# A change to a kernel

A Trainium2 kernel in raw Bass. Each change is traced through the code before it is run; then its result is given, and at the end why.

## The inputs

From the reference program:

~~~python
D_MODEL = 1024
BATCH = 1
SEQ = 1024
DEPTH = 2
GRID_W = 64
CTX_LEN = 256
HEAD_DIM = 64
BRANCH_W = D_MODEL // 2
MIX_W = 2 * BRANCH_W
NA_HEADS = BRANCH_W // HEAD_DIM
NA_WIN_ROWS = 8
NA_WIN_COLS = 16
GQA_HEADS = BRANCH_W // HEAD_DIM
GQA_KV_HEADS = 2
GQA_GROUP = GQA_HEADS // GQA_KV_HEADS
GQA_KV_W = GQA_KV_HEADS * HEAD_DIM
ROPE_THETA = 10000.0
ROPE_FREQS = HEAD_DIM // 4
Q_BLOCK = 128
RWKV_HEADS = BRANCH_W // HEAD_DIM
DECAY_LORA = 32
ICLR_LORA = 32
HY_WIDTH = BRANCH_W
HY_ORDER = 2
HY_POS_BANDS = 16
HY_POS_DIM = 1 + 2 * HY_POS_BANDS
HY_FILTER_HIDDEN = 64
HY_DECAY_TARGET = 1e-2
HY_FAST_DECAY_PCT = 0.3
HY_SLOW_DECAY_PCT = 1.5
NORM_EPS = 1e-6
RWKV_GN_EPS = 64e-5
N_ATTN_LAYERS = (DEPTH + 1) // 2
N_REC_LAYERS = DEPTH // 2
ATTN_SPLITS = (BRANCH_W, BRANCH_W, BRANCH_W, BRANCH_W, BRANCH_W, GQA_KV_W, GQA_KV_W, BRANCH_W)
ATTN_IN = 6 * BRANCH_W + 2 * GQA_KV_W
RWKV_SHIFT_W = 3 * BRANCH_W + 2 * DECAY_LORA + 2 * ICLR_LORA
DEPTH_2 = 1
CHUNK = 128
def setup_inputs(seed=0):
    out = dict(first_inputs(seed))
    for name, value in second_inputs(seed + 1).items():
        if name != "x":
            out[name + "_2"] = value
    return out
def setup_inputs(seed=0):
    import zlib
    import numpy as np
    out = dict(_drawn_inputs(seed))
    spreads = {}
    factors = {'gqa_q_gain': 6.051,
     'gqa_k_gain': 5.809,
     'rwkv_w_up': 3.58,
     'rwkv_gn_w': 4.69,
     'rwkv_gn_b': 3.771}
    for name, (base, spread) in spreads.items():
        noise = np.random.default_rng([zlib.crc32(name.encode()), seed]).standard_normal(out[name].shape)
        drawn = base * np.exp(spread * noise) if base else spread * noise
        out[name] = jnp.asarray(drawn.astype(out[name].dtype))
    for name, factor in factors.items():
        out[name] = (out[name] * factor).astype(out[name].dtype)
    return out
~~~

## The kernel

This version passes the check below. Parts that the changes do not touch are left out, as marked.

~~~python
from contextlib import ExitStack
import numpy as np
# ... lines 3 to 8 stand in the diff
P = 128
D = 1024
KT = D // P
LAT = 1024
CTX = 256
TOK = LAT + CTX
LT = LAT // P
# ... lines 16 to 22 left out
FF = 2816
NORM_EPS = 1e-6
class Linked:
    def __init__(self, eng, sem):
        self.eng, self.sem, self.n = eng, sem, 0
    def __call__(self, ins):
# ... lines 29 to 34 stand in the diff
    def __enter__(self):
        return self
    def sb(self, name, shape, dt=F32, side="left"):
        return self.stack.enter_context(self.nc.sbuf_tensor(f"{self.name}_{name}", shape, dt, side=side))
    def ps(self, name, shape=(P, 512), dt=F32):
        return self.stack.enter_context(self.nc.psum_tensor(f"{self.name}_{name}", list(shape), dt))
    def sem(self, name):
        s = self.stack.enter_context(self.nc.semaphore(f"{self.name}_{name}"))
        self.sems.append(s)
        return s
# ... lines 45 to 54 left out
def adaln_stage(nc, ap, pre, keep):
    name = "ada" + pre
    with Stage(nc, name) as st:
# ... lines 58 to 66 left out
        w_in, small_in, silu, spread, cols_mm, gate_mm, dve_seq = (st.sem(n) for n in (
# ... lines 68 to 70 left out
        with nc.Block() as block:
# ... lines 72 to 81 left out
            def _(act):
                act.wait_ge(small_in, 80)
                nc.scalar.activation(sc[:, :, :], cc[:, :, :], ACT.Silu).then_inc(silu, 1)
# ... lines 85 to 102 left out
            def _(dve):
# ... lines 104 to 114 left out
                dve.wait_ge(gate_mm, 1)
                for v in range(2):
# ... lines 117 to 122 stand in the diff
    with Stage(nc, name) as st:
        x = [st.sb(f"x{p}", [P, D]) for p in range(2)]
        y = [st.sb(f"y{p}", [P, D]) for p in range(2)] if y_of else None
# ... lines 126 to 131 stand in the diff
        loaded = [st.sem(f"loaded{p}") for p in range(2)]
# ... lines 133 to 138 stand in the diff
                rms_of.append((p, "y"))
            if z_row is not None:
# ... lines 141 to 147 left out
                def _(sp):
                    sp.dma_start(row[:, :], rowsrc.partition_broadcast(P)).then_inc(row_in, 16)
                    sp.wait_ge(row_in, 16)
        with nc.Fori(lo, hi) as i:
            with nc.Block() as block:
# ... lines 153 to 165 left out
                def _(act):
                    for n, (p, what) in enumerate(rms_of):
                        src = y[p] if what == "y" else x[p]
                        act.wait_ge(loaded[p], nload)
                        act.wait_ge(z_ready, n + 1)
                        nc.scalar.activation(sq[:, :], src[:, :], ACT.Square, accum_out=ss[:, n:n + 1]).then_inc(ss_ready, 1)
                        act.wait_ge(ms_ready, n + 1)
                        nc.scalar.activation(rs[:, n:n + 1], ss[:, n:n + 1], ACT.Sqrt).then_inc(rt_ready, 1)
                        if what == "n":
                            for b in range(2):
# ... lines 176 to 184 stand in the diff
                        for p in range(2):
                            pe.wait_ge(xn_ready, p + 1)
                            for b in range(2):
# ... lines 188 to 190 left out
                                mm.then_inc(trans, 1)
                @block.vector
                def _(dve):
# ... lines 194 to 200 left out
                    for p in range(2):
# ... lines 202 to 220 left out
                        if xT is not None:
                            dve.sem_inc(z_ready, 1)
                            rstd(n)
                            dve.tensor_scalar(t[p][:, :], x[p][:, :], rs[:, n:n + 1], None, ALU.mult).then_inc(xn_ready, 1)
                            n += 1
            st.clear()
# ... lines 227 to 260 stand in the diff
            def _(pe):
                for r in range(R):
# ... lines 263 to 295 stand in the diff
    with Stage(nc, f"prep{lo}") as st:
# ... lines 297 to 301 left out
        gain = st.sb("gain", [P, NH, HD])
# ... lines 303 to 305 left out
        pt = [st.ps(f"pt{i}") for i in range(8)]
        loaded = [st.sem(f"loaded{p}") for p in range(2)]
        gains_in, ss_ready, ms_ready, rt_ready, roped, trans, evac_a, evac_v, stored, dve_seq = (st.sem(n) for n in (
# ... lines 309 to 311 left out
            def _(sp):
                sp.dma_start(gq[:, 0, :], ap["gqa_q_gain"][0].partition_broadcast(P)).then_inc(gains_in, 16)
                sp.dma_start(gq[:, 1, :], ap["gqa_k_gain"][0].partition_broadcast(P)).then_inc(gains_in, 16)
            @block.vector
            def _(dve):
                link = Linked(dve, dve_seq)
                dve.wait_ge(gains_in, 32)
                link(dve.tensor_scalar(gain[:, 0:8, :], gq[:, 0:1, :].to_broadcast([P, 8, HD]), HD ** -0.5, None, ALU.mult))
                link(dve.tensor_copy(gain[:, 8:10, :], gq[:, 1:2, :].to_broadcast([P, 2, HD])))
# ... lines 321 to 408 left out
        pt = [st.ps(f"pt{i}") for i in range(3)]
# ... lines 410 to 421 left out
        scored, maxed, probs, trans, turned, summed, normed, stored, dve_seq, bias_ready = (st.sem(n) for n in (
            "scored", "maxed", "probs", "trans", "turned", "summed", "normed", "stored", "dve_seq", "bias_ready"))
# ... lines 424 to 426 left out
            tl = units[x]["tiles"]
            groups.append([list(range(g, min(g + 4, len(tl)))) for g in range(0, len(tl), 4)])
        first = [0]
# ... lines 430 to 447 left out
                def _(sp):
                    loads(sp, idx, bufs, loaded)
                    sp.wait_ge(normed, len(work))
                    o_out(sp, idx, o, stored)
                if window is not None:
                    @block.gpsimd
                    def _(pool):
                        for s in range(2):
                            pool.wait_ge(loaded[s], NLOAD[s])
                            for c, off in enumerate((8, 6, 4, 2, 0)):
                                pool.tensor_tensor(bias[s][:, c, :], table[s][:, off * HD:off * HD + 640], mask[:, c, :], ALU.add).then_inc(bias_ready, 1)
# ... lines 459 to 494 left out
                                mm = pe.matmul(po[w % 2][:, 0:HD], probT[w % 2][:, t, :], v[ks][:, u["tiles"][t], :],
                                               start=(t == 0), stop=(t == len(u["tiles"]) - 1))
# ... lines 497 to 566 left out
        zeroed, filled, stored = (st.sem(n) for n in ("zeroed", "filled", "stored"))
        with nc.Block() as block:
            @block.vector
            def _(dve):
                dve.memset(pad[:, :, :], 0.0).then_inc(zeroed, 1)
# ... lines 572 to 579 left out
def na_stage(nc, ap, ident, U, QT, REP, O):
# ... lines 581 to 598 left out
    ov = O[:, 0:HW].rearrange("(x p) (j s d) -> j p x s d", p=P, s=2, d=HD)
# ... lines 600 to 604 left out
def gqa_stage(nc, ap, ident, U, QT, O):
# ... lines 606 to 616 left out
    ov = O[:, HW:2 * HW].rearrange("(x p) (g j s d) -> g j p x s d", p=P, j=2, s=2, d=HD)
# ... lines 618 to 644 left out
def gated_stage(nc, name, ident, tiles, xT, o_of, gates_of):
    with Stage(nc, name) as st:
        o = [st.sb(f"o{p}", [P, D]) for p in range(2)]
# ... lines 648 to 654 stand in the diff
                def _(sp):
                    for p in range(2):
                        sp.dma_start(g[p][:, 0:HW], gates_of(0)(i, p)).then_inc(loaded[p], 16)
                        sp.dma_start(g[p][:, HW:D], gates_of(1)(i, p)).then_inc(loaded[p], 16)
                        sp.dma_start(o[p][:, :], o_of(i, p)).then_inc(loaded[p], 16)
                @block.scalar
                def _(act):
                    for p in range(2):
                        act.wait_ge(loaded[p], 48)
# ... lines 664 to 670 stand in the diff
                    for p in range(2):
                        dve.wait_ge(silu, p + 1)
# ... lines 673 to 681 stand in the diff
                        pe.wait_ge(gated, p + 1)
                        for b in range(2):
                            for k in range(4):
                                mm = pe.transpose(pt[2 * p + b][:, k * P:(k + 1) * P], o[p][:, (4 * b + k) * P:(4 * b + k + 1) * P], ident[:, :])
                            mm.then_inc(trans, 1)
# ... lines 687 to 689 left out
RW = 1664
# ... lines 691 to 697 left out
        zeroed, stored = st.sem("zeroed"), st.sem("stored")
        with nc.Block() as block:
            @block.vector
            def _(dve):
                dve.memset(z[:, :], 0.0).then_inc(zeroed, 1)
            @block.sync
            def _(sp):
                sp.wait_ge(zeroed, 1)
                for r in PAD_ROWS:
                    sp.dma_start(U2[r:r + 1, :], z[:, :]).then_inc(stored, 16)
                sp.wait_ge(stored, 48)
def rwkv_feature_stage(nc, ap, ident, U2, FE, segments):
    with Stage(nc, "feat") as st:
# ... lines 711 to 723 left out
        pt = st.ps("pt")
# ... lines 725 to 731 left out
            def _(dve):
                dve.memset(wup[:, :, :], 0.0).then_inc(zeroed, 1)
# ... lines 734 to 746 left out
        for tiles, row0, out0 in segments:
# ... lines 748 to 1045 left out
                                    dve.tensor_tensor(q4[d][HALF[b], x, :, HALF[b]], F[d][c][HALF[b], fld, :, :], ex[d][HALF[b], ee, :, :], ALU.mult).then_inc(s["scaled"], 1)
# ... lines 1047 to 1116 left out
        const_in, stored = st.sem("const_in"), st.sem("stored")
        loaded = [st.sem(f"loaded{p}") for p in range(2)]
        done = [st.sem(f"done{p}") for p in range(2)]
        seq = [st.sem(f"seq{p}") for p in range(2)]
        with nc.Block() as block:
            @block.sync
            def _(sp):
                for a in range(3):
                    sp.dma_start(taps[:, a, :], ap["hy_short"][0, a].partition_broadcast(P)).then_inc(const_in, 16)
                sp.wait_ge(const_in, 48)
# ... lines 1127 to 1150 left out
                def _(dve):
                    conv(dve, 0)
                @block.gpsimd
                def _(pool):
                    conv(pool, 1)
            st.clear()
def hyena_stage(nc, ap, HX, O):
    with Stage(nc, "hy") as st:
        z = st.sb("z", [P, LT, HW])
        with Stage(nc, "hyp") as sr:
# ... lines 1161 to 1165 left out
            KS = st.sb("KS", [P, 2, 8, HW])
            YS = st.sb("YS", [P, 2, 8, HW])
# ... lines 1168 to 1192 left out
        small_in, set_, hid_mm, reduced, sine, taps_mm, taps_out, squared, sums, root, seq, z_in, nyq = (sf.sem(n) for n in names)
# ... lines 1194 to 1301 left out
        ks = ss.sb("ks", [P, 2, HW])
# ... lines 1303 to 1305 left out
        k_mm, k_out, z_mm, z_out, seq = (ss.sem(n) for n in ("k_mm", "k_out", "z_mm", "z_out", "seq"))
# ... lines 1307 to 1323 left out
                def _(sp):
                    for b in range(2):
                        sp.dma_start(Fm[b][:, :, :, :], ap["dft"].rearrange("(n q) p t r f -> n q p t r f", q=2)[jj, b]).then_inc(f_in[b], 16)
# ... lines 1327 to 1343 left out
                def _(act):
                    for b in range(2):
                        for r in range(2):
                            act.wait_ge(z_mm, 2 * b + r + 1)
                            nc.scalar.copy(zs[b][:, r, :], bank[3 * r + 2][:, :]).then_inc(z_out, 1)
# ... lines 1349 to 1368 left out
                def _(sp):
                    for b in range(2):
                        sp.dma_start(Fm[b][:, :, :, :], ap["dft"].rearrange("(n q) p t r f -> n q p t r f", q=2)[jj, b]).then_inc(f_in[b], 16)
# ... lines 1372 to 1380 left out
                def _(act):
                    for b in range(2):
                        for r in range(2):
                            act.wait_ge(z_mm, 2 * b + r + 1)
                            nc.scalar.copy(zs[b][:, r, :], bank[2 * b + r][:, :]).then_inc(z_out, 1)
# ... lines 1386 to 1401 left out
        G = [st.sb(f"G{b}", [P, 16, P]) for b in range(2)]
# ... lines 1403 to 1405 left out
        acc = [st.ps(f"acc{b}") for b in range(2)]
        skip_in = st.sem("skip_in")
        g_in = [st.sem(f"g_in{b}") for b in range(2)]
        mm_done, out, stored, seq = (st.sem(n) for n in ("mm_done", "out", "stored", "seq"))
        with nc.Block() as block:
            @block.sync
            def _(sp):
                sp.dma_start(skip[:, :], ap["hy_skip"][0, order].partition_broadcast(P)).then_inc(skip_in, 16)
                sp.wait_ge(skip_in, 16)
# ... lines 1415 to 1475 left out
        const_in, ms_ready, rt_ready, centred, squared, done, stored = (st.sem(n) for n in (
            "const_in", "ms_ready", "rt_ready", "centred", "squared", "done", "stored"))
        loaded = [st.sem(f"loaded{p}") for p in range(2)]
        bonus_in = [st.sem(f"bonus_in{p}") for p in range(2)]
        seq, pseq = st.sem("seq"), st.sem("pseq")
        with nc.Block() as block:
            @block.sync
            def _(sp):
                sp.dma_start(cst[:, 0, :], ap["rwkv_gn_w"][0].partition_broadcast(P)).then_inc(const_in, 16)
                sp.dma_start(cst[:, 1, :], ap["rwkv_gn_b"][0].partition_broadcast(P)).then_inc(const_in, 16)
                sp.dma_start(cst[:, 2, :], ap["rwkv_r_k"][0].rearrange("h d -> (h d)").partition_broadcast(P)).then_inc(const_in, 16)
                sp.wait_ge(const_in, 48)
# ... lines 1488 to 1552 left out
        loaded, x_ready, exped, lns, lf, mm_done, seq = (st.sem(n) for n in ("loaded", "x_ready", "exped", "lns", "lf", "mm_done", "seq"))
        with nc.Block() as block:
            @block.sync
            def _(sp):
                sp.dma_start(f[:, :, :], U3[:, 2560:2568].rearrange("(n p) h -> p n h", p=P)).then_inc(loaded, 16)
                sp.dma_start(b[:, :], ap["b_forget_2"][0].partition_broadcast(P)).then_inc(loaded, 16)
                sp.dma_start(tri[:, :], ap["tri128"]).then_inc(loaded, 16)
            @block.scalar
            def _(act):
                act.wait_ge(x_ready, 1)
                nc.scalar.activation(g[:, :, :], g[:, :, :], ACT.Exp).then_inc(exped, 1)
                act.wait_ge(exped, 1)
                nc.scalar.activation(g[:, :, :], g[:, :, :], ACT.Ln, bias=1.0).then_inc(lns, 1)
# ... lines 1566 to 1593 left out
        pt = [st.ps(f"pt{i}") for i in range(8)]
        loaded = [st.sem(f"loaded{p}") for p in range(2)]
        filled = [st.sem(f"filled{p}") for p in range(2)]
        trans, evac, stored = (st.sem(n) for n in ("trans", "evac", "stored"))
# ... lines 1598 to 1625 left out
                def _(act):
                    for p in range(2):
                        for g in (0, 2):
                            act.wait_ge(trans, 4 * p + g + 1)
                            nc.scalar.copy(tb[:, 4 * g:4 * g + 4, p * P:(p + 1) * P], pt[4 * p + g][0:KF, :].rearrange("p (b t) -> p b t", t=P)).then_inc(evac_a, 1)
# ... lines 1631 to 1650 left out
    ov = O[:, HW:D].rearrange("(x p) (j s d) -> j p x s d", p=P, s=2, d=HD)
# ... lines 1652 to 1669 left out
        pt = [st.ps(f"pt{i}") for i in range(3)]
        pm = [st.ps(f"pm{i}") for i in range(2)]
        const_in, trans, gelu, centred, squared, ms_ready, rt_ready, v_ready, mixed, done, stored, seq = (st.sem(n) for n in (
            "const_in", "trans", "gelu", "centred", "squared", "ms_ready", "rt_ready", "v_ready", "mixed", "done", "stored", "seq"))
# ... lines 1674 to 1683 left out
            def _(pe):
                pe.wait_ge(const_in, 80)
                for g in range(HEADS):
                    pe.transpose(pt[g // 4][:, (g % 4) * P:(g % 4 + 1) * P], ws[:, g, :], ident[:, :])
                pe.transpose(pt[2][:, 0:HEADS], bs[:, :], ident[0:HEADS, 0:HEADS]).then_inc(trans, 1)
# ... lines 1689 to 1748 left out
def merge_stage(nc, ident, O, xT, gain):
    with Stage(nc, "merge") as st:
        x = [st.sb(f"x{p}", [P, D]) for p in range(2)]
        sq = st.sb("sq", [P, D])
        ss = st.sb("ss", [P, 4])
# ... lines 1754 to 1760 stand in the diff
                def _(sp):
                    for p in range(2):
                        sp.dma_start(x[p][:, :], rows(O[0:LAT], True)[i, p]).then_inc(loaded[p], 16)
                @block.scalar
                def _(act):
                    for p in range(2):
                        act.wait_ge(loaded[p], 16)
                        for h in range(2):
                            nc.scalar.activation(sq[:, h * HW:(h + 1) * HW], x[p][:, h * HW:(h + 1) * HW], ACT.Square,
                                                 accum_out=ss[:, 2 * p + h:2 * p + h + 1]).then_inc(ss_ready, 1)
                        if p == 0:
                            act.wait_ge(ss_ready, 2)
                    act.wait_ge(ms_ready, 1)
                    nc.scalar.activation(rs[:, :], ss[:, :], ACT.Sqrt).then_inc(rt_ready, 1)
# ... lines 1775 to 1782 stand in the diff
                    dve.wait_ge(ss_ready, 4)
                    dve.tensor_scalar(ss[:, :], ss[:, :], 1.0 / HW, NORM_EPS, ALU.mult, ALU.add).then_inc(ms_ready, 1)
                    dve.wait_ge(rt_ready, 1)
# ... lines 1786 to 1790 left out
                def _(pe):
                    for n in range(4):
                        pe.wait_ge(scaled, n + 1)
                        for k in range(4):
                            mm = pe.transpose(pt[n][:, k * P:(k + 1) * P], x[n // 2][:, (4 * (n % 2) + k) * P:(4 * (n % 2) + k + 1) * P], ident[:, :])
# ... lines 1796 to 1854 stand in the diff
    ov = out[:, n0:n0 + n].rearrange("r (j b n) -> j b r n", b=2, n=wn)
    gemm_stage(nc, name, xT, kt, mt, lambda j, b: wv[j, b], n // (2 * wn), wn,
               lambda j, b, m: ov[j, b][row_of(m):row_of(m) + P, :])
def build(nc, ap, out, scratch, part="ab"):
# ... lines 1859 to 1866 left out
    YS = [scratch(f"YS{d}", (LAT, HW)) for d in range(2)]
# ... lines 1868 to 1876 left out
    Y4 = scratch("Y4", (LAT, D))
    x, ctx = ap["x"][0], ap["ctx"][0]
    def pair(dram, first=0):
        v = rows(dram, True)
        return lambda i, p: v[i + (-first), p] if first else v[i, p]
    with Stage(nc, "main") as st:
# ... lines 1883 to 1886 left out
        with nc.Block() as block:
            @block.sync
            def _(sp):
                sp.dma_start(ident[:, :], ap["ident"]).then_inc(const_in, 16)
                for g, (src, lo, hi) in enumerate((("pre_mix_gain_2", 0, 8), ("pre_ffn_gain_2", 0, 8), ("out_norm_a_gain_2", 0, 4), ("out_norm_b_gain_2", 4, 8))):
                    to = {0: 0, 1: 2, 2: 1, 3: 1}[g]
                    sp.dma_start(gains[:, to, lo:hi], cols(ap[src][0]), allow_slow_non_contiguous=True).then_inc(const_in, 16)
                sp.wait_ge(const_in, 80)
        for pre in ("attn", "rec"):
            mods[pre] = (st.sb(f"modA_{pre}", [P, 2, KT]), st.sb(f"modB_{pre}", [P, 2, KT]), st.sb(f"gate_{pre}", [P, 2, D]))
# ... lines 1897 to 1903 stand in the diff
        window_table_stage(nc, ap, REP)
        attn_prep_stage(nc, ap, ident, U1, QT, (0, 5), 0, 0)
# ... lines 1906 to 1917 stand in the diff
            gemm(nc, "g3", xT, KT, LT + CT, ap["rec_w_in"][0], U2, 0, RW, 416, place)
            gemm(nc, "g4", xT, KT, LT, ap["rec_w_in"][0], U2, RW, REC_IN - RW, 320, place)
# ... lines 1920 to 1923 left out
        hyena_conv3_stage(nc, ap, U2, HX)
# ... lines 1925 to 1935 stand in the diff
            csum = s3.sb("csum", [P, LT, HEADS])
            forget_stage(nc, ap, U3, csum)
            fox_prep_stage(nc, ident, U3, csum, QF)
# ... lines 1939 to 1954 stand in the diff
    feats, window, dft, idft, alt = hyena_constants()
# ... lines 1956 to 1981 left out
~~~

## The check

Each version is built for the chip and then run in the instruction-level simulator with its race detector on. The run must end, and the outputs must be finite and agree with the reference within bounds. A version can fail by a data race, a semaphore race, a deadlock, NaN or inf, wrong values, a read of memory that it has not written, or a refusal by the build. The simulator fills memory that was never written with NaN and refuses most reads of bytes that still belong to an earlier tile.

## Change 1, to the kernel above

~~~diff
--- before.py
+++ after.py
@@ -3,6 +3,7 @@
 import concourse.bass as bass
 from concourse import mybir
 F32 = mybir.dt.float32
+F32R = mybir.dt.float32r
 ACT = mybir.ActivationFunctionType
 ALU = mybir.AluOpType
 AX = mybir.AxisListType
@@ -29,6 +30,10 @@
         self.n += 1
         ins.then_inc(self.sem, 1)
         self.eng.wait_ge(self.sem, self.n)
+def high(eng, to, src):
+    return eng.tensor_copy(to, src)
+def low(eng, to, src, hi):
+    return eng.tensor_tensor(to, src, hi.bitcast(F32), ALU.subtract)
 class Stage:
     def __init__(self, nc, name):
         self.nc, self.name, self.stack, self.sems, self.n = nc, name, ExitStack(), [], 0
@@ -117,6 +122,18 @@
                     for h in range(2):
                         s = slice(512 * h, 512 * h + 512)
                         link(dve.tensor_tensor(gate[:, v, s], pg[2 * v + h][:, :], brow[:, s], ALU.add))
+def split_blocks(nc, pool, xT, xf, i, evac, split):
+    n = 0
+    for p in range(2):
+        to = bass.ds(i * 2 * P + p * P, P)
+        for b in range(2):
+            ks = slice(4 * b, 4 * b + 4)
+            pool.wait_ge(evac, 8 * p + 4 * b + 4)
+            high(pool, xT[0][:, ks, to], xf[:, p, ks, :]).then_inc(split, 1)
+            n += 1
+            pool.wait_ge(split, n)
+            low(pool, xT[1][:, ks, to], xf[:, p, ks, :], xT[0][:, ks, to]).then_inc(split, 1)
+            n += 1
 def norm_stage(nc, name, ident, tiles, xT, x_of, y_of=None, gate=None, y_row=None, z_row=None, z_out=None,
                modA=None, modB=None):
     lo, hi = tiles
@@ -126,6 +143,7 @@
         sq = st.sb("sq", [P, D])
         t = [st.sb(f"t{p}", [P, D]) for p in range(2)]
         row = st.sb("row", [P, D])
+        xf = st.sb("xf", [P, 2, KT, P]) if xT else None
         ss = st.sb("ss", [P, 8])
         rs = st.sb("rs", [P, 8])
         pt = [st.ps(f"pt{i}") for i in range(4)]
@@ -133,6 +151,7 @@
         row_in = st.sem("row_in")
         z_ready, ss_ready, ms_ready, rt_ready, xn_ready, trans, evac, stored, dve_seq, zz = (st.sem(n) for n in (
             "z_ready", "ss_ready", "ms_ready", "rt_ready", "xn_ready", "trans", "evac", "stored", "dve_seq", "zz"))
+        split = st.sem("split")
         rms_of = []
         for p in range(2):
             if y_row is not None:
@@ -176,9 +195,13 @@
                                 act.wait_ge(trans, 2 * p + b + 1)
                                 for k in range(4 * b, 4 * b + 4, 1):
                                     nc.scalar.activation(
-                                        xT[:, k, bass.ds(i * 2 * P + p * P, P)], pt[2 * p + b][:, (k % 4) * P:(k % 4 + 1) * P],
+                                        xf[:, p, k, :], pt[2 * p + b][:, (k % 4) * P:(k % 4 + 1) * P],
                                         ACT.Identity, scale=modA[:, k:k + 1],
                                         bias=(modB[:, k:k + 1] if modB is not None else 0.0)).then_inc(evac, 1)
+                if xT is not None:
+                    @block.gpsimd
+                    def _(pool):
+                        split_blocks(nc, pool, xT, xf, i, evac, split)
                 @block.tensor
                 def _(pe):
                     if xT is not None:
@@ -227,34 +250,38 @@
 def gemm_stage(nc, name, xT, kt, mt, w_of, nb, wn, out_of):
     R = 4 if mt % 4 == 0 else 5
     per = mt // R
+    G = 4
+    kg = kt // G
     with Stage(nc, name) as st:
-        w = [st.sb(f"w{b}", [P, kt, wn]) for b in range(2)]
+        w = st.sb("w", [P, kt, wn])
+        wh = [st.sb(f"wh{b}", [P, kt, wn], F32R) for b in range(2)]
+        wl = [st.sb(f"wl{b}", [P, kt, wn], F32R) for b in range(2)]
         o = [st.sb(f"o{r}", [P, wn]) for r in range(R)]
         acc = [st.ps(f"acc{r}") for r in range(R)]
-        w_in = [st.sem(f"w_in{b}") for b in range(2)]
+        w_in, high_out, low_out = st.sem("w_in"), st.sem("high_out"), st.sem("low_out")
         summed = [st.sem(f"summed{r}") for r in range(R)]
         emptied = [st.sem(f"emptied{r}") for r in range(R)]
         stored = [st.sem(f"stored{r}") for r in range(R)]
         with nc.Block() as block:
             @block.sync
             def _(sp):
-                for b in range(2):
-                    sp.dma_start(w[b][:, :, :], w_of(0, b)).then_inc(w_in[b], 16)
+                sp.dma_start(w[:, :, :], w_of(0, 0)).then_inc(w_in, 16)
                 for r in range(R):
                     sp.sem_inc(stored[r], 16)
-                def stores(j, b):
+                def block_of(j, b, following):
+                    if following is not None:
+                        sp.wait_ge(low_out, (j * 2 + b) * G + G)
+                        sp.dma_start(w[:, :, :], w_of(*following)).then_inc(w_in, 16)
                     for m in range(mt):
                         r = m % R
                         sp.wait_ge(emptied[r], (j * 2 + b) * per + m // R + 2)
                         sp.dma_start(out_of(j, b, m), o[r][:, :]).then_inc(stored[r], 16)
                 if nb > 1:
                     with sp.Fori(0, nb - 1) as j:
-                        for b in range(2):
-                            stores(j, b)
-                            sp.wait_ge(summed[R - 1], (j * 2 + b) * per + per)
-                            sp.dma_start(w[b][:, :, :], w_of(j + 1, b)).then_inc(w_in[b], 16)
-                for b in range(2):
-                    stores(nb - 1, b)
+                        block_of(j, 0, (j, 1))
+                        block_of(j, 1, (j + 1, 0))
+                block_of(nb - 1, 0, (nb - 1, 1))
+                block_of(nb - 1, 1, None)
                 for r in range(R):
                     sp.wait_ge(stored[r], 16 * (2 * nb * per + 1))
             @block.tensor
@@ -263,33 +290,55 @@
                     pe.sem_inc(emptied[r], 1)
                 with pe.Fori(0, nb) as j:
                     for b in range(2):
-                        pe.wait_ge(w_in[b], j * 16 + 16)
                         for m in range(mt):
                             r = m % R
                             pe.wait_ge(emptied[r], (j * 2 + b) * per + m // R + 1)
                             for k in range(kt):
-                                mm = pe.matmul(acc[r][:, 0:wn], xT[:, k, m * P:(m + 1) * P], w[b][:, k, :],
-                                               start=(k == 0), stop=(k == kt - 1))
+                                if m == 0 and k % kg == 0:
+                                    pe.wait_ge(low_out, (j * 2 + b) * G + k // kg + 1)
+                                for n, (x, v) in enumerate(((0, wh), (0, wl), (1, wh))):
+                                    mm = pe.matmul(acc[r][:, 0:wn], xT[x][:, k, m * P:(m + 1) * P], v[b][:, k, :],
+                                                   start=(k == 0 and n == 0), stop=(k == kt - 1 and n == 2))
                             mm.then_inc(summed[r], 1)
-            def copies(eng, odd):
-                with eng.Fori(0, nb) as j:
-                    for b in range(2):
-                        for m in range(mt):
-                            r = m % R
-                            if m % 2 != odd:
-                                continue
-                            eng.wait_ge(summed[r], (j * 2 + b) * per + m // R + 1)
-                            eng.wait_ge(stored[r], (j * 2 + b) * per * 16 + m // R * 16 + 16)
-                            if odd:
-                                nc.scalar.copy(o[r][:, :], acc[r][:, 0:wn]).then_inc(emptied[r], 1)
-                            else:
-                                nc.vector.tensor_copy(o[r][:, :], acc[r][:, 0:wn]).then_inc(emptied[r], 1)
+            def evacuate(eng, j, b, m):
+                r = m % R
+                eng.wait_ge(summed[r], (j * 2 + b) * per + m // R + 1)
+                eng.wait_ge(stored[r], (j * 2 + b) * per * 16 + m // R * 16 + 16)
+            def program(eng, odd, evac, split):
+                split(0, 0)
+                def block_of(j, b, following):
+                    mine = [m for m in range(mt) if m % 2 == odd]
+                    for n, m in enumerate(mine):
+                        evacuate(eng, j, b, m)
+                        evac(j, b, m)
+                        if n == 1 and following is not None:
+                            split(*following)
+                if nb > 1:
+                    with eng.Fori(0, nb - 1) as j:
+                        block_of(j, 0, (j, 1))
+                        block_of(j, 1, (j + 1, 0))
+                block_of(nb - 1, 0, (nb - 1, 1))
+                block_of(nb - 1, 1, None)
             @block.scalar
             def _(act):
-                copies(act, 1)
+                def split(j, b):
+                    act.wait_ge(w_in, (j * 2 + b) * 16 + 16)
+                    for g in range(G):
+                        ks = slice(g * kg, (g + 1) * kg)
+                        nc.scalar.copy(wh[b][:, ks, :], w[:, ks, :]).then_inc(high_out, 1)
+                def evac(j, b, m):
+                    nc.scalar.copy(o[m % R][:, :], acc[m % R][:, 0:wn]).then_inc(emptied[m % R], 1)
+                program(act, 1, evac, split)
             @block.vector
             def _(dve):
-                copies(dve, 0)
+                def split(j, b):
+                    for g in range(G):
+                        ks = slice(g * kg, (g + 1) * kg)
+                        dve.wait_ge(high_out, (j * 2 + b) * G + g + 1)
+                        low(dve, wl[b][:, ks, :], w[:, ks, :], wh[b][:, ks, :]).then_inc(low_out, 1)
+                def evac(j, b, m):
+                    dve.tensor_copy(o[m % R][:, :], acc[m % R][:, 0:wn]).then_inc(emptied[m % R], 1)
+                program(dve, 0, evac, split)
 def attn_prep_stage(nc, ap, ident, U, QT, pairs, rope_rows, row0):
     NH = 10
     lo, hi = pairs
@@ -648,7 +697,7 @@
         g = [st.sb(f"g{p}", [P, D]) for p in range(2)]
         pt = [st.ps(f"pt{i}") for i in range(4)]
         loaded = [st.sem(f"loaded{p}") for p in range(2)]
-        silu, gated, trans, evac = (st.sem(n) for n in ("silu", "gated", "trans", "evac"))
+        silu, gated, trans, evac, split = (st.sem(n) for n in ("silu", "gated", "trans", "evac", "split"))
         with nc.Fori(*tiles) as i:
             with nc.Block() as block:
                 @block.sync
@@ -664,7 +713,7 @@
                         nc.scalar.activation(g[p][:, :], g[p][:, :], ACT.Silu).then_inc(silu, 1)
                     for p in range(2):
                         act.wait_ge(trans, 2 * p + 1)
-                        nc.scalar.copy(xT[:, 0:4, bass.ds(i * 2 * P + p * P, P)],
+                        nc.scalar.copy(xT[0][:, 0:4, bass.ds(i * 2 * P + p * P, P)],
                                        pt[2 * p][:, :].rearrange("p (b t) -> p b t", t=P)).then_inc(evac, 1)
                 @block.vector
                 def _(dve):
@@ -673,9 +722,16 @@
                         dve.wait_ge(loaded[p], 48)
                         dve.tensor_tensor(o[p][:, :], o[p][:, :], g[p][:, :], ALU.mult).then_inc(gated, 1)
                     for p in range(2):
+                        to = bass.ds(i * 2 * P + p * P, P)
                         dve.wait_ge(trans, 2 * p + 2)
-                        dve.tensor_copy(xT[:, 4:8, bass.ds(i * 2 * P + p * P, P)],
-                                        pt[2 * p + 1][:, :].rearrange("p (b t) -> p b t", t=P)).then_inc(evac, 1)
+                        high(dve, xT[0][:, 4:8, to], pt[2 * p + 1][:, :].rearrange("p (b t) -> p b t", t=P)).then_inc(split, 1)
+                        for b in range(2):
+                            if b:
+                                dve.wait_ge(split, p + 1)
+                            else:
+                                dve.wait_ge(evac, p + 1)
+                            low(dve, xT[1][:, 4 * b:4 * b + 4, to], pt[2 * p + b][:, :].rearrange("p (b t) -> p b t", t=P),
+                                xT[0][:, 4 * b:4 * b + 4, to])
                 @block.tensor
                 def _(pe):
                     for p in range(2):
@@ -1754,7 +1810,8 @@
         rs = st.sb("rs", [P, 4])
         pt = [st.ps(f"pt{i}") for i in range(4)]
         loaded = [st.sem(f"loaded{p}") for p in range(2)]
-        ss_ready, ms_ready, rt_ready, scaled, trans, evac, seq = (st.sem(n) for n in ("ss_ready", "ms_ready", "rt_ready", "scaled", "trans", "evac", "seq"))
+        ss_ready, ms_ready, rt_ready, scaled, trans, evac, split, seq = (st.sem(n) for n in ("ss_ready", "ms_ready", "rt_ready", "scaled", "trans", "evac", "split", "seq"))
+        xf = st.sb("xf", [P, 2, KT, P])
         with nc.Fori(0, LT // 2) as i:
             with nc.Block() as block:
                 @block.sync
@@ -1775,8 +1832,11 @@
                     for n in range(4):
                         act.wait_ge(trans, n + 1)
                         for k in range(4 * (n % 2), 4 * (n % 2) + 4):
-                            nc.scalar.activation(xT[:, k, bass.ds(i * 2 * P + (n // 2) * P, P)], pt[n][:, (k % 4) * P:(k % 4 + 1) * P],
-                                                 ACT.Copy if False else ACT.Identity, scale=gain[:, k:k + 1]).then_inc(evac, 1)
+                            nc.scalar.activation(xf[:, n // 2, k, :], pt[n][:, (k % 4) * P:(k % 4 + 1) * P],
+                                                 ACT.Identity, scale=gain[:, k:k + 1]).then_inc(evac, 1)
+                @block.gpsimd
+                def _(pool):
+                    split_blocks(nc, pool, xT, xf, i, evac, split)
                 @block.vector
                 def _(dve):
                     link = Linked(dve, seq)
@@ -1796,59 +1856,182 @@
                         mm.then_inc(trans, 1)
             st.clear()
 def ffn_in_stage(nc, ap, xT, hT):
-    NF_T = FF // P
+    turns = FF // P // 2
     wv = ap["w_ffn_in_2"][0].rearrange("(k p) (u j b n) -> j b u p k n", p=P, u=2, b=2, n=P)
     with Stage(nc, "ffi") as st:
-        w = [st.sb(f"w{b}", [P, 2, KT, P]) for b in range(2)]
-        g = [st.sb(f"g{b}", [P, LAT]) for b in range(2)]
+        w = [st.sb(f"w{u}", [P, KT, P]) for u in range(2)]
+        wh = [st.sb(f"wh{u}", [P, KT, P], F32R) for u in range(2)]
+        wl = [st.sb(f"wl{u}", [P, KT, P], F32R) for u in range(2)]
+        g = st.sb("g", [P, LAT])
         acc = [[st.ps(f"acc{b}{i}") for i in range(4)] for b in range(2)]
-        w_in = [st.sem(f"w_in{b}") for b in range(2)]
-        summed = [st.sem(f"summed{b}") for b in range(2)]
-        silu = [st.sem(f"silu{b}") for b in range(2)]
-        done = [st.sem(f"done{b}") for b in range(2)]
-        turns = NF_T // 2
+        w_in, high_out, low_out, summed = ([st.sem(f"{n}{u}") for u in range(2)] for n in ("w_in", "high_out", "low_out", "summed"))
+        silu, done = st.sem("silu"), st.sem("done")
+        def tiles(eng, tile):
+            with eng.Fori(0, turns - 1) as j:
+                tile(j * 2, 0, (j, 1))
+                tile(j * 2 + 1, 1, (j + 1, 0))
+            tile(2 * turns - 2, 0, (turns - 1, 1))
+            tile(2 * turns - 1, 1, None)
         with nc.Block() as block:
             @block.sync
             def _(sp):
-                for b in range(2):
-                    for u in range(2):
-                        sp.dma_start(w[b][:, u, :, :], wv[0, b, u]).then_inc(w_in[b], 16)
-                with sp.Fori(0, turns - 1) as j:
-                    for b in range(2):
-                        sp.wait_ge(summed[b], j * 2 + 2)
+                for u in range(2):
+                    sp.dma_start(w[u][:, :, :], wv[0, 0, u]).then_inc(w_in[u], 16)
+                def tile(t, b, following):
+                    if following is not None:
                         for u in range(2):
-                            sp.dma_start(w[b][:, u, :, :], wv[j + 1, b, u]).then_inc(w_in[b], 16)
+                            sp.wait_ge(low_out[u], t + 1)
+                            sp.dma_start(w[u][:, :, :], wv[following[0], following[1], u]).then_inc(w_in[u], 16)
+                tiles(sp, tile)
             @block.tensor
             def _(pe):
-                for b in range(2):
-                    pe.sem_inc(done[b], 1)
-                with pe.Fori(0, turns) as j:
-                    for b in range(2):
-                        pe.wait_ge(w_in[b], j * 32 + 32)
-                        pe.wait_ge(done[b], j + 1)
-                        for u in range(2):
-                            for h in range(2):
-                                for k in range(KT):
-                                    mm = pe.matmul(acc[b][2 * u + h][:, :], w[b][:, u, k, :], xT[:, k, h * 512:(h + 1) * 512], start=(k == 0), stop=(k == KT - 1))
-                            mm.then_inc(summed[b], 1)
+                pe.sem_inc(done, 2)
+                def tile(t, b, following):
+                    pe.wait_ge(done, t + 1)
+                    for u in range(2):
+                        pe.wait_ge(low_out[u], t + 1)
+                        for h in range(2):
+                            for k in range(KT):
+                                for n, (v, x) in enumerate(((wh, 0), (wh, 1), (wl, 0))):
+                                    mm = pe.matmul(acc[b][2 * u + h][:, :], v[u][:, k, :], xT[x][:, k, h * 512:(h + 1) * 512],
+                                                   start=(k == 0 and n == 0), stop=(k == KT - 1 and n == 2))
+                        mm.then_inc(summed[u], 1)
+                tiles(pe, tile)
             @block.scalar
             def _(act):
-                with act.Fori(0, turns) as j:
-                    for b in range(2):
-                        act.wait_ge(summed[b], j * 2 + 1)
-                        act.wait_ge(done[b], j + 1)
-                        for h in range(2):
-                            nc.scalar.activation(g[b][:, h * 512:(h + 1) * 512], acc[b][h][:, :], ACT.Silu).then_inc(silu[b], 1)
+                def split(t, u):
+                    act.wait_ge(w_in[u], t * 16 + 16)
+                    nc.scalar.copy(wh[u][:, :, :], w[u][:, :, :]).then_inc(high_out[u], 1)
+                for u in range(2):
+                    split(0, u)
+                def tile(t, b, following):
+                    act.wait_ge(summed[0], t + 1)
+                    if following is not None:
+                        split(t + 1, 0)
+                    act.wait_ge(done, t + 2)
+                    for h in range(2):
+                        nc.scalar.activation(g[:, h * 512:(h + 1) * 512], acc[b][h][:, :], ACT.Silu).then_inc(silu, 1)
+                    if following is not None:
+                        act.wait_ge(summed[1], t + 1)
+                        split(t + 1, 1)
+                tiles(act, tile)
             @block.vector
             def _(dve):
-                with dve.Fori(0, turns) as j:
-                    for b in range(2):
-                        dve.wait_ge(summed[b], j * 2 + 2)
-                        dve.wait_ge(silu[b], j * 2 + 2)
-                        for h in range(2):
-                            ins = dve.tensor_tensor(hT[:, bass.ds(j * 2 + b, 1), h * 512:(h + 1) * 512], g[b][:, h * 512:(h + 1) * 512].unsqueeze(1),
-                                                    acc[b][2 + h][:, :].unsqueeze(1), ALU.mult)
-                        ins.then_inc(done[b], 1)
+                def split(t, u):
+                    dve.wait_ge(high_out[u], t + 1)
+                    low(dve, wl[u][:, :, :], w[u][:, :, :], wh[u][:, :, :]).then_inc(low_out[u], 1)
+                for u in range(2):
+                    split(0, u)
+                def tile(t, b, following):
+                    if following is not None:
+                        split(t + 1, 0)
+                    dve.wait_ge(summed[1], t + 1)
+                    if following is not None:
+                        split(t + 1, 1)
+                    dve.wait_ge(silu, t * 2 + 2)
+                    for h in range(2):
+                        ins = dve.tensor_tensor(hT[:, bass.ds(t, 1), h * 512:(h + 1) * 512], g[:, h * 512:(h + 1) * 512].unsqueeze(1),
+                                                acc[b][2 + h][:, :].unsqueeze(1), ALU.mult)
+                    ins.then_inc(done, 1)
+                tiles(dve, tile)
+def ffn_out_stage(nc, w, hT, out):
+    kt = FF // P
+    wv = w.rearrange("(k p) (h n) -> h k p n", p=P, n=512)
+    ov = out.rearrange("(m p) (h n) -> h m p n", p=P, n=512)
+    with Stage(nc, "g8") as st:
+        wr = [st.sb(f"wr{s}", [P, 512]) for s in range(2)]
+        wh = [st.sb(f"wh{s}", [P, 512], F32R) for s in range(2)]
+        wl = [st.sb(f"wl{s}", [P, 512], F32R) for s in range(2)]
+        hh = [st.sb(f"hh{s}", [P, LAT], F32R) for s in range(2)]
+        hl = [st.sb(f"hl{s}", [P, LAT], F32R) for s in range(2)]
+        o = [st.sb(f"o{r}", [P, 512]) for r in range(LT)]
+        acc = [st.ps(f"acc{r}") for r in range(LT)]
+        w_in = [st.sem(f"w_in{s}") for s in range(2)]
+        h_high, h_low, w_high, w_low, step_done, summed, emptied_a, emptied_v, stored = (st.sem(n) for n in (
+            "h_high", "h_low", "w_high", "w_low", "step_done", "summed", "emptied_a", "emptied_v", "stored"))
+        def steps(eng, half, step):
+            step(half * kt, 0, 0, "first")
+            step(half * kt + 1, 1, 1, "")
+            with eng.Fori(1, kt // 2 - 1) as j:
+                for s in range(2):
+                    step(j * 2 + (half * kt + s), j * 2 + s, s, "")
+            step(half * kt + kt - 2, kt - 2, 0, "")
+            step(half * kt + kt - 1, kt - 1, 1, "last")
+        with nc.Block() as block:
+            @block.sync
+            def _(sp):
+                for s in range(2):
+                    sp.dma_start(wr[s][:, :], wv[0, s]).then_inc(w_in[s], 16)
+                for half in range(2):
+                    with sp.Fori(0, kt // 2 - 1) as j:
+                        for s in range(2):
+                            sp.wait_ge(w_low, j * 2 + (half * kt + s + 1))
+                            sp.dma_start(wr[s][:, :], wv[half, j * 2 + (2 + s)]).then_inc(w_in[s], 16)
+                    if half == 0:
+                        for s in range(2):
+                            sp.wait_ge(w_low, kt - 2 + s + 1)
+                            sp.dma_start(wr[s][:, :], wv[1, s]).then_inc(w_in[s], 16)
+                    for m in range(LT):
+                        sp.wait_ge(emptied_a if m % 2 else emptied_v, half * LT // 2 + m // 2 + 1)
+                        sp.dma_start(ov[half, m], o[m][:, :]).then_inc(stored, 16)
+                sp.wait_ge(stored, 16 * 2 * LT)
+            @block.tensor
+            def _(pe):
+                for half in range(2):
+                    def step(n, k, s, place):
+                        pe.wait_ge(h_low, n + 1)
+                        pe.wait_ge(w_low, n + 1)
+                        for m in range(LT):
+                            if place == "first" and half:
+                                pe.wait_ge(emptied_a if m % 2 else emptied_v, m // 2 + 1)
+                            for i, (x, v) in enumerate(((hh, wh), (hh, wl), (hl, wh))):
+                                mm = pe.matmul(acc[m][:, :], x[s][:, m * P:(m + 1) * P], v[s][:, :],
+                                               start=(place == "first" and i == 0), stop=(place == "last" and i == 2))
+                            if place == "last":
+                                mm.then_inc(summed, 1)
+                        if place != "last":
+                            mm.then_inc(step_done, 1)
+                    steps(pe, half, step)
+                    if half == 0:
+                        pe.sem_inc(step_done, 1)
+            @block.scalar
+            def _(act):
+                for half in range(2):
+                    def step(n, k, s, place):
+                        if type(n) is not int or n >= 2:
+                            act.wait_ge(step_done, n + (-1))
+                        nc.scalar.copy(hh[s][:, :].unsqueeze(1), hT[:, bass.ds(k, 1), :]).then_inc(h_high, 1)
+                    steps(act, half, step)
+                    for m in range(1, LT, 2):
+                        act.wait_ge(summed, half * LT + m + 1)
+                        if half:
+                            act.wait_ge(stored, 16 * LT)
+                        nc.scalar.copy(o[m][:, :], acc[m][:, :]).then_inc(emptied_a, 1)
+            @block.vector
+            def _(dve):
+                for half in range(2):
+                    def step(n, k, s, place):
+                        if type(n) is not int or n >= 2:
+                            dve.wait_ge(step_done, n + (-1))
+                        dve.wait_ge(h_high, n + 1)
+                        low(dve, hl[s][:, :].unsqueeze(1), hT[:, bass.ds(k, 1), :], hh[s][:, :].unsqueeze(1)).then_inc(h_low, 1)
+                    steps(dve, half, step)
+                    for m in range(0, LT, 2):
+                        dve.wait_ge(summed, half * LT + m + 1)
+                        if half:
+                            dve.wait_ge(stored, 16 * LT)
+                        dve.tensor_copy(o[m][:, :], acc[m][:, :]).then_inc(emptied_v, 1)
+            @block.gpsimd
+            def _(pool):
+                for half in range(2):
+                    def step(n, k, s, place):
+                        if type(n) is not int or n >= 2:
+                            pool.wait_ge(step_done, n + (-1))
+                        pool.wait_ge(w_in[s], (n + (2 - s)) * 8)
+                        high(pool, wh[s][:, :], wr[s][:, :]).then_inc(w_high, 1)
+                        pool.wait_ge(w_high, n + 1)
+                        low(pool, wl[s][:, :], wr[s][:, :], wh[s][:, :]).then_inc(w_low, 1)
+                    steps(pool, half, step)
 def gemm(nc, name, xT, kt, mt, w, out, n0, n, wn, row_of=lambda m: m * P):
     assert n % (2 * wn) == 0
     wv = w[:, n0:n0 + n].rearrange("(k p) (j b n) -> j b p k n", p=P, b=2, n=wn)
@@ -1897,7 +2080,7 @@
             adaln_stage(nc, ap, pre, mods[pre])
         A, B, G = mods["attn"]
         with Stage(nc, "l1") as s1:
-            xT = s1.sb("xT", [P, KT, TOK])
+            xT = [s1.sb(n, [P, KT, TOK], F32R) for n in ("x_high", "x_low")]
             norm_stage(nc, "n1", ident, (0, LT // 2), xT, pair(x), modA=A[:, 0, :], modB=B[:, 0, :])
             norm_stage(nc, "n1c", ident, (LT // 2, 5), xT, pair(ctx, LT // 2), modA=A[:, 1, :], modB=B[:, 1, :])
             gemm(nc, "g1", xT, KT, LT + CT, ap["attn_w_in"][0], U1, 0, ATTN_IN, 416)
@@ -1906,12 +2089,12 @@
         na_stage(nc, ap, ident, U1, QT, REP, O1)
         gqa_stage(nc, ap, ident, U1, QT, O1)
         with Stage(nc, "l1b") as s1:
-            xT = s1.sb("xT", [P, KT, TOK])
+            xT = [s1.sb(n, [P, KT, TOK], F32R) for n in ("x_high", "x_low")]
             gated_stage(nc, "gt1", ident, (0, 5), xT, pair(O1), lambda h: pair(U1[:, 1536:2048] if h == 0 else U1[:, 2816:3328]))
             gemm(nc, "g2", xT, KT, LT + CT, ap["attn_w_out"][0], Y1, 0, D, 512)
         A2, B2, G2 = mods["rec"]
         with Stage(nc, "l2") as s2:
-            xT = s2.sb("xT", [P, KT, TOK])
+            xT = [s2.sb(n, [P, KT, TOK], F32R) for n in ("x_high", "x_low")]
             norm_stage(nc, "n2", ident, (0, LT // 2), xT, pair(x), y_of=pair(Y1[0:LAT]), gate=G[:, 0, :], z_out=pair(X1), modA=A2[:, 0, :], modB=B2[:, 0, :])
             norm_stage(nc, "n2c", ident, (LT // 2, 5), xT, pair(ctx, LT // 2), y_of=pair(Y1), gate=G[:, 1, :], modA=A2[:, 1, :], modB=B2[:, 1, :])
             place = lambda m: LAT0 + m * P if m < LT else CTX0 + (m - LT) * P
@@ -1925,11 +2108,11 @@
         hyena_stage(nc, ap, HX, O2)
         lat2 = U2[LAT0:LAT0 + LAT]
         with Stage(nc, "l2b") as s2:
-            xT = s2.sb("xT", [P, KT, LAT])
+            xT = [s2.sb(n, [P, KT, LAT], F32R) for n in ("x_high", "x_low")]
             gated_stage(nc, "gt2", ident, (0, 4), xT, pair(O2), lambda h: pair(lat2[:, RW:RW + HW] if h == 0 else lat2[:, REC_IN - HW:REC_IN]))
             gemm(nc, "g5", xT, KT, LT, ap["rec_w_out"][0], Y2, 0, D, 512)
         with Stage(nc, "l3") as s3:
-            xT = s3.sb("xT", [P, KT, LAT])
+            xT = [s3.sb(n, [P, KT, LAT], F32R) for n in ("x_high", "x_low")]
             norm_stage(nc, "n3", ident, (0, 4), xT, pair(X1), y_of=pair(Y2), gate=G2[:, 0, :], z_row=ap["final_norm"], z_out=pair(H0), modA=gains[:, 0, :])
             gemm(nc, "g6", xT, KT, LT, ap["w_in_2"][0], U3, 0, BLK_IN, 428)
         with Stage(nc, "l3a") as s3:
@@ -1939,16 +2122,16 @@
         fox_stage(nc, ap, ident, U3, QF, O3)
         spatial_stage(nc, ap, ident, U3, O3)
         with Stage(nc, "l3b") as s3:
-            xT = s3.sb("xT", [P, KT, LAT])
+            xT = [s3.sb(n, [P, KT, LAT], F32R) for n in ("x_high", "x_low")]
             merge_stage(nc, ident, O3, xT, gains[:, 1, :])
             gemm(nc, "g7", xT, KT, LT, ap["w_out_2"][0], Y3, 0, D, 512)
         with Stage(nc, "l4") as s4:
-            hT = s4.sb("hT", [P, FF // P, LAT])
             with Stage(nc, "l4a") as s5:
-                xT = s5.sb("xT", [P, KT, LAT])
+                xT = [s5.sb(n, [P, KT, LAT], F32R) for n in ("x_high", "x_low")]
                 norm_stage(nc, "n4", ident, (0, 4), xT, pair(H0), y_of=pair(Y3), y_row=ap["post_mix_gain_2"][0], z_out=pair(H2), modA=gains[:, 2, :])
+                hT = s4.sb("hT", [P, FF // P, LAT], side="right")
                 ffn_in_stage(nc, ap, xT, hT)
-            gemm(nc, "g8", hT, FF // P, LT, ap["w_ffn_out_2"][0], Y4, 0, D, 256)
+            ffn_out_stage(nc, ap["w_ffn_out_2"][0], hT, Y4)
         norm_stage(nc, "n5", ident, (0, 4), None, pair(H2), y_of=pair(Y4), y_row=ap["post_ffn_gain_2"][0], z_out=pair(out[0]))
 def constants():
     tri, keep, lev, lev0 = scan_constants()
~~~

### Trace

1. The diff, hunk by hunk.
 - `F32R`, `high`, `low`: a rounded copy and its residual.
 - `split_blocks`: Pool fills `xT[0]` and `xT[1]` from `xf`, using `evac` and `split`.
 - `norm_stage`: adds `xf` (8 KiB per partition) and `split`. ACT now writes `xf`.
 - `gemm_stage`: one raw `w`, pairs `wh` and `wl`, semaphores `high_out` and `low_out`, three matmuls per k.
 - `gated_stage`: ACT and DVE write the high part, DVE writes the low part from PSUM.
 - `merge_stage`: as in the norm.
 - `ffn_in_stage`: single `wh[u]`/`wl[u]`, single `g`, eight banks as before.
 - `ffn_out_stage`: new, eight banks, all compute engines, nine shared semaphores plus `w_in[s]`.
 - `build`: `xT` becomes a pair of F32R tensors, and `hT` moves to the right side.

2. `split_blocks`. Does each wait match? ACT raises `evac` once per k, four per (p, b), so the waits are 4, 8, 12, 16 for `8 * p + 4 * b + 4`. Pool's `split` reaches 1 before the first `low`, then 3, 5, 7. `pool.wait_ge(split, n)` closes the read of `xT[0]` after its write. Pool touches only SBUF. `split` comes from `st.sem`, so it is in `st.sems`. The body of `clear` is left out. With `xT` None, both `xf` and the Pool block are skipped.

3. `gated_stage`. DVE waits `trans` 2p+2, writes `xT[0][:, 4:8]` and raises `split` to p+1. For b=0 it waits `evac` p+1, ACT's copy out of `pt[2p]`, so ACT is off that bank. For b=1 it waits `split` p+1. One input is PSUM and one SBUF, which is legal. `evac` is now raised by ACT alone, and the printed waits agree.

4. `gemm_stage`, counting B = 2j+b, G=4, kg=2. SP loads block 0, waits `low_out` 4, then loads block 1 into `w`. Every `low` waits for its own `high_out`, so 4 means that both readers have left `w`. Only one load is in flight on `w_in`: 16, 32, 48.
 Can `wh[b]` be overwritten early? For mt=8, ACT splits B+1 after evacuating m=1 and m=3 of block B, and DVE after m=0 and m=2. Each waited on `summed` for block B. The Trainium skill's page on TensorE says matmuls complete in program order, so block B-1 has finished with that buffer. For mt=10 the same pairs are m=1,3 and m=0,2.

5. Can `gemm_stage` lock? PE in block B+1 needs `low_out` 4(B+1)+1. DVE needs `high_out`, ACT needs `w_in`, and SP issues that load at the start of block B, after storing block B-1. Block B-1 empties without that load. At nb=4 the last two blocks follow `Fori(0, 3)` with B=6 and 7, and the final `following` is None. At nb=1 the plain blocks 0 and 1 run. No cycle.

6. `ffn_in_stage`. `done` starts at 2. PE tile t waits t+1, so tile t-2 has left `acc[b]`. ACT waits t+2 before writing `g`, so tile t-1 has read it. ACT overwrites `wh[0]` after `summed[0]` t+1 and `wh[1]` after `summed[1]` t+1. DVE's `wl` follows through `high_out[u]` t+2. For t=0, 10 and 21 the values hold; at 21 no split follows. ACT raises both `silu` before its second split, and DVE's second split waits on ACT, which needs `done` t+2 from tile t-1. That closes without a cycle.

7. Space at its fullest printed place, inside `ffn_in_stage`: `xT` 64 KiB, `hT` 88 KiB, the stage 28 KiB, gates and small tensors nearly 17 KiB. That is about 197 KiB against about 208 KiB. The left-out main tensors (lines 1883 to 1886) are likely `ident` and `gains`, already counted. Is the late `hT` sound? It opens on the `right` side, so closing `xT` on the left does not disturb it. `g2` is lower: 80 + 90 + 17 KiB.

8. `ffn_out_stage`, loads. `w_in[s]` is awaited at `(n + (2 - s)) * 8`: n=0 gives 16, n=1 gives 16, n=22 gives 192, the twelfth load. SP reloads slot s after `w_low` n+1. The halves load k=0..21 each. Output counts: half 1 evacuations wait `stored` 128, all of half 0, and the end is 256.

9. `ffn_out_stage`, slot reuse. Step n waits `step_done` n-1, meant as steps 0..n-2 finished. Steps 0..20 each raise it on a matmul, giving 21. Step 21 is "last" and raises only `summed`. Then `pe.sem_inc(step_done, 1)` makes 22. Step 22 gives 23, and step 43 waits 42, which arithmetic supplies.
 Does that bare increment prove that step 21 has finished? It is attached to no matmul. The Trainium skill's PSUM page says that a sequencer increment after a matmul waits only for dispatch, not completion, and that it is not a completion signal.

10. Who relies on it? Step 23 uses slot 1, last read by step 21.
 - ACT waited `summed` 8 before step 23, so `hh[1]` is safe.
 - DVE waited only `summed` 7, but its step 23 also waits `h_high` 24, which follows ACT's `summed` 8. `hl[1]` closes.
 - Pool has no evacuation. Its step 23 waits `step_done` 22, `w_in[1]` 192, then writes `wh[1]` and later `wl[1]`. The twelfth load on `w_in[1]` was released by `w_low` 22, Pool's own work.
 So nothing but the bare increment separates Pool's write from the 24 matmuls of step 21 that read `wh[1]` and `wl[1]`. PE's wait on `emptied_*` in step 22 comes after the increment and binds PE, not Pool.

11. Could the same increment also meet `step_done` 21 in place of step 20's? PE's waits for step 21 ask `h_low` and `w_low` 22, whose producers needed `step_done` only 20. The increment is therefore not tied to step 20's completion either, a semaphore fault in kind. It would be met at step 22, if increments of one engine are judged unordered.

12. Weighing. Precision and accumulation flags are sound, with `start` only at the first of three products. The finding is Pool's overwrite of `wh[1]` at step 23 against step 21's reads. It is unordered on the printed lines, though a simulator that orders a bare increment behind PE's earlier work would let it through, and in that case everything else traced here holds. The forecast is a data race, held with moderate confidence, with the semaphore form of the fault next.

Verdict before the run: it fails with a data race (chance of passing: 45 in 100).

### Result

The version failed with a semaphore race.

~~~text
SemaphoreRace: PE (I-18585) increments semaphore 107:g8_step_done from 21 to 22 and is not ordered after Pool (I-19021)'s wait for it >= 21, which can be met by PE (I-18558) (incremented it to 21) and also by this update: on hardware the wait may pass after either.
~~~

## Trying a fix

Step 11 found this: Pool's wait for `step_done` 21 is step 22's, increment 21 is step 20's matmul, and 22 is the bare `pe.sem_inc(step_done, 1)`. Step 21's last matmul must raise `step_done`; `summed` then gets seven counts a half. This also closes step 10's overwrite.

~~~diff
--- before.py
+++ after.py
@@ -1988,11 +1988,8 @@
                                 mm = pe.matmul(acc[m][:, :], x[s][:, m * P:(m + 1) * P], v[s][:, :],
                                                start=(place == "first" and i == 0), stop=(place == "last" and i == 2))
-                            if place == "last":
+                            if place == "last" and m < LT - 1:
                                 mm.then_inc(summed, 1)
-                        if place != "last":
-                            mm.then_inc(step_done, 1)
+                        mm.then_inc(step_done, 1)
                     steps(pe, half, step)
-                    if half == 0:
-                        pe.sem_inc(step_done, 1)
             @block.scalar
             def _(act):
@@ -2004,5 +2001,8 @@
                     steps(act, half, step)
                     for m in range(1, LT, 2):
-                        act.wait_ge(summed, half * LT + m + 1)
+                        if m == LT - 1:
+                            act.wait_ge(step_done, (half + 1) * kt)
+                        else:
+                            act.wait_ge(summed, half * (LT - 1) + m + 1)
                         if half:
                             act.wait_ge(stored, 16 * LT)
@@ -2018,5 +2018,5 @@
                     steps(dve, half, step)
                     for m in range(0, LT, 2):
-                        dve.wait_ge(summed, half * LT + m + 1)
+                        dve.wait_ge(summed, half * (LT - 1) + m + 1)
                         if half:
                             dve.wait_ge(stored, 16 * LT)
~~~

Every step now raises `step_done` from its last matmul, in program order, so step 23's wait for 22 covers all reads of step 21. ACT takes bank 7 at counts 22 and 44; `summed` ends at 14, and the other banks wait 1 to 7 and 8 to 14. No wait closes a cycle and no space is added. The risk is a fault in the second half or in the last norm, which the first run never reached. Chance of passing: 88 in 100.

The patched version passed the check.

The run confirms that the simulator accepts the patched order and values; the patched version was not run on a chip. The patch cures the fault: each `step_done` count is now a matmul's completion. It gives up neither the split nor Pool's part, and drops no overlap but the unsafe one. The forecast's "which the first run never reached" is too wide: the message already names Pool's wait of step 22, the first step of the second half.

## Why change 1 failed

Where each increment adds 1, as here, one that a wait does not count is safe only when it is ordered after the wait or after the counted increments. The bare one is neither. On the printed lines PE waits for nothing from Pool's step 22 before it, so it is not ordered after Pool's wait. By the Trainium skill's PSUM page a sequencer increment waits only for the dispatch of earlier instructions, so it is not ordered after step 20's last matmul either. Before the change, `g8` went through `gemm_stage`, where a weight reload waited for `summed`, raised by matmuls. By that page a chip can be harmed (not run): Pool may overwrite `wh[0]` under step 20's matmuls, or `wh[1]` under step 21's.

The trace in hindsight. Step 12 went wrong. Steps 9 to 11 had found the bare increment, and step 11 asked the right question: "Could the same increment also meet `step_done` 21 in place of step 20's?" It answered that the increment is not tied to step 20, then hedged with "if increments of one engine are judged unordered". Step 12 ranked the overwrite of `wh[1]` at step 23 above it and never compared the two in time.

The printed code settles the order. Pool reaches the wait for 21 at step 22, one step before the wait for 22 that guards `wh[1]`. The missing order at the wait does not depend on the schedule. The page cited in step 9 also weakened the hedge, since it separates a matmul's completion increment from a sequencer one.

Step 10's overwrite was a true consequence of the same line. The patched version does not have it, because `step_done` 22 now comes from step 21's last matmul.

To carry over. Where a bare `sem_inc` shares a semaphore with completion increments, on the tensor queue or another, check each wait that does not count the bare one. It is safe if it is ordered after that wait, or after the increments that the wait counts. Where each increment adds 1 and it is ordered after neither, it can stand in for unfinished work. Here the check reported that race at the wait for 21, not the later overwrite of `wh[1]`.
